# A change to a kernel

A Trainium2 kernel in raw Bass. Each change is traced through the code before it is run; then its result is given, and at the end why.

## The inputs

From the reference program:

~~~python
D_MODEL = 1024
BATCH = 1
SEQ = 256
DEPTH = 2
CTX_LEN = 256
GRID_W = 64
MIX_WIDTH = D_MODEL
A_WIDTH = MIX_WIDTH // 2
A_GROUPS = 4
A_GROUP_CH = A_WIDTH // A_GROUPS
A_CHUNK = 128
NA_HEADS = 8
NA_HEAD_DIM = (MIX_WIDTH - A_WIDTH) // NA_HEADS
NA_WIDTH = NA_HEADS * NA_HEAD_DIM
NA_WIN_ROWS = 8
NA_WIN_COLS = 16
O_NA_Q = 2 * A_WIDTH
O_NA_K = O_NA_Q + NA_WIDTH
O_NA_V = O_NA_K + NA_WIDTH
AB_IN_WIDTH = O_NA_V + NA_WIDTH
FN_WIDTH = MIX_WIDTH // 2
FN_GROUPS = 4
FN_GROUP_CH = FN_WIDTH // FN_GROUPS
GLA_HEADS = 4
GLA_VAL_WIDTH = MIX_WIDTH - FN_WIDTH
GLA_KEY_WIDTH = GLA_VAL_WIDTH // 2
GLA_DK = GLA_KEY_WIDTH // GLA_HEADS
GLA_DV = GLA_VAL_WIDTH // GLA_HEADS
GLA_LOW_RANK = 16
GLA_GATE_TEMP = 16.0
GLA_CHUNK = 64
O_Q = FN_WIDTH
O_K = O_Q + GLA_KEY_WIDTH
O_V = O_K + GLA_KEY_WIDTH
O_G = O_V + GLA_VAL_WIDTH
O_A = O_G + GLA_VAL_WIDTH
CD_IN_WIDTH = O_A + 2 * GLA_LOW_RANK
FFN_HIDDEN = -(-8 * D_MODEL // (3 * 256)) * 256
ROPE_BASE = 10000.0
RMS_EPS = 1e-6
def setup_inputs(seed=0):
    out = dict(first_inputs(seed))
    for name, value in second_inputs(seed + 1).items():
        if name != "x":
            out[name + "_2"] = value
    return out
def setup_inputs(seed=0):
    import zlib
    import numpy as np
    out = dict(_drawn_inputs(seed))
    spreads = {}
    factors = {'ab_sgu_norm_w': 4.17,
     'ab_sgu_b': 4.471,
     'ab_rel_bias': 4.228,
     'cd_decay_b_fwd': 5.575,
     'cd_decay_b_bwd': 6.329,
     'cd_head_norm_w': 4.107,
     'ev_ckv_gain_2': 6.802,
     'ev_sinks_2': 52.553,
     'od_pe_k_2': 37.632,
     'od_pe_v_2': 4.453}
    for name, (base, spread) in spreads.items():
        noise = np.random.default_rng([zlib.crc32(name.encode()), seed]).standard_normal(out[name].shape)
        drawn = base * np.exp(spread * noise) if base else spread * noise
        out[name] = jnp.asarray(drawn.astype(out[name].dtype))
    for name, factor in factors.items():
        out[name] = (out[name] * factor).astype(out[name].dtype)
    return out
~~~

## The kernel

This version passes the check below. Parts that the changes do not touch are left out, as marked.

~~~python
from contextlib import ExitStack
import itertools
import math
import numpy as np
import concourse.bass as bass
from concourse import mybir
F32 = mybir.dt.float32
U32 = mybir.dt.uint32
F32R = mybir.dt.float32r
BF16 = mybir.dt.bfloat16
ALU = mybir.AluOpType
ACT = mybir.ActivationFunctionType
AX_X = mybir.AxisListType.X
P = 128
D = 1024
DC = D // P
SEQ = 256
# ... lines 18 to 20 left out
FC = FFN // P
# ... lines 22 to 28 left out
TILES = 16
SLOT = TILES * P
RING = 6
# ... lines 32 to 53 left out
SLOTS_ADA = 16 * DC // TILES
# ... lines 55 to 63 left out
SLOTS_FFN = FC * 3 * DC // TILES
SLOTS_MOE = EXPERTS * (FE // P) * 3 * DC // TILES
SLOTS_EXPERT = SLOTS_MOE // EXPERTS
FFN_AT = [SLOTS_ADA + 10 + 4]
# ... lines 68 to 74 left out
    def up(self, name, n=1):
        self.count[name] = self.count.get(name, 0) + n
        v = self.count[name]
        return v + self.i * self.per[name] if self.i is not None and name in self.per else v
    def enter(self, i, per):
        self.i, self.per, self.before = i, per, dict(self.count)
# ... lines 81 to 86 left out
def build(nc, stream, ada_stream, c_rows, small, x_t, ctx_t, mem_t, ab_bias, sgu, t5_bias, band_bias, cmp_bias, out):
    with ExitStack() as ctx:
        def sb(name, cols, dt=F32):
            return ctx.enter_context(nc.sbuf_tensor(name, [P, cols], dt))
        sems = {}
        def sem(name):
            if name not in sems:
                sems[name] = ctx.enter_context(nc.semaphore(name))
            return sems[name]
# ... lines 96 to 101 left out
        arena_part = sb("arena_part", ARENA, F32R)
# ... lines 103 to 117 left out
        h_part = hs_part[:, :].rearrange("p (c t) -> p c t", c=DC)
        modv = mod[:, :].rearrange("p (l n s) -> p l n s", l=2, n=48)
        scalev = mod_scale[:, :].rearrange("p (l m c s) -> p l m c s", l=2, m=2, c=DC)
        def small_at(name, pattern=None, **dims):
            a, w = COL[name]
            v = consts[:, a:a + w]
            return v.rearrange(pattern, **dims) if pattern else v
        ident, ones = small_at("ident"), small_at("ones")
        neg_sinks = neg_sink[:, :].rearrange("p (g i) -> p g i", g=2)
        def area(at, cols, pattern=None, **dims):
            assert at + cols <= ARENA, (at, cols)
            v = arena[:, at:at + cols]
            return v.rearrange(pattern, **dims) if pattern else v
        def part_area(at, cols, pattern=None, **dims):
            v = arena_part[:, at:at + cols]
            return v.rearrange(pattern, **dims) if pattern else v
# ... lines 134 to 166 left out
        ab_high = part_area(11264, 4096, "p (c t) -> p c t", c=DC)
        mixed_high = part_area(2048, 4096, "p (c t) -> p c t", c=DC)
        ab_slot_high = {AB_AT + n: part_area(15360 + SLOT * (n % 2), SLOT) for n in range(10)}
        out_slot_high = {AB_AT + 10 + n: part_area(at, SLOT) for n, at in enumerate((10240, 6144, 0, 6144))}
        sq_out = area(8192, DC * TT, "p (c t) -> p c t", c=DC)
        in_high = part_area(0, 4096, "p (c t) -> p c t", c=DC)
        act_buf = area(17408, 512)
        act_low = part_area(4096, 2048, "p (f t) -> p f t", f=FB)
        act_high = part_area(6144, 2048, "p (f t) -> p f t", f=FB)
        down_acc = area(8192, 4096, "p (c t) -> p c t", c=DC)
        silu_buf = [area(12288 + 512 * i, 512) for i in range(2)]
        slot_high = [part_area(13312 + SLOT * i, SLOT) for i in range(2)]
        next_high = part_area(10240, DC * SEQ, "p (c t) -> p c t", c=DC)
        cd_high = part_area(6144, DC * TT, "p (c t) -> p c t", c=DC)
        lowrank_high, lowrank_low = (part_area(12288 + 256 * i, 256, "p (c n) -> p c n", c=DC) for i in range(2))
        def next_slot_high(j, slots, at=8192):
            first = FFN_AT[j] + SLOTS_FFN
            highs = {first + 1 + i: slot_high[(first + i) % 2] for i in range(slots - 1)}
            return highs | {first: part_area(at, SLOT)}
# ... lines 186 to 194 stand in the diff
            GA += cols
            return area(GA - cols, cols, pattern, **dims)
        fT = ga(1024, "p (g t) -> p g t", g=4)
# ... lines 198 to 233 left out
        q_oT = area(0, 2048, "p (c t) -> p c t", c=8)
        kcT, vcT, ksT, kwT = (area(2048 + 256 * i, 256) for i in range(4))
        vs_vw = area(3072, 512, "p (t e) -> p t e", t=2)
# ... lines 237 to 245 stand in the diff
                      hv[:, 4:8, SEQ:TT].rearrange("p (t j) e -> p t j e", t=2)]
        x_tok_high = part_area(0, 2048, "p (t e) -> p t e", t=2)
        x_tok_low = part_area(2048, 2048, "p (t e) -> p t e", t=2)
        x_e_high, x_e_low = (hs_part[:, at:at + 2048].rearrange("p (c s) -> p c s", c=DC) for at in (0, 2048))
        acc_high, acc_low = part_area(4096, 1024), part_area(5120, 1024)
        e_high = [part_area(6144 + 512 * i, 512, "p (f s) -> p f s", f=FB) for i in range(2)]
        e_low = [part_area(7168 + 512 * i, 512, "p (f s) -> p f s", f=FB) for i in range(2)]
        e_silu = [area(8192 + 512 * i, 512) for i in range(2)]
        e_hid = [area(9216 + 512 * i, 512) for i in range(2)]
        pick_T = part_area(10240, 512, "p (e t) -> p e t", e=2)
        slot_gate = area(10752, 2)
        pick = part_area(11264, 512, "p (t s) -> p t s", t=2)
        moe_high = [part_area(12288 + SLOT * i, SLOT) for i in range(RING)]
# ... lines 259 to 277 left out
        def moe_slot(n):
            r = (FIRST + n) % RING
            return slice(r * SLOT, (r + 1) * SLOT), moe_high[r]
# ... lines 281 to 292 left out
        class Book(Tally):
# ... lines 294 to 331 left out
            def freed(self, turn):
                return free(self._turn(turn)[0]), self._nth(turn) + 1
            def all_freed(self, first, n):
                return [self.freed(t) for t in range(max(first, first + n - BANKS), first + n)]
# ... lines 336 to 353 left out
        class Weights:
# ... lines 355 to 362 left out
            def tiles(self, n=1):
# ... lines 364 to 383 left out
        def products(book, w, n_out, rhs, cols, kc=DC, ready=None, after=None):
# ... lines 385 to 411 left out
        def token_products(book, w, lhs, tiles, n=2, cols=512):
# ... lines 413 to 424 left out
        def keep_busy(book, n, cols=SEQ):
# ... lines 426 to 441 left out
        def sum_pe(book, name, at, cols, chunks=DC):
# ... lines 443 to 460 left out
        def rstd_pe(book, cols, busy=0):
# ... lines 462 to 464 left out
        def root_act(book, cols, eps_at, n=D):
            b = book.next_bank()
            book.eng.wait_ge(full(b), book.filled())
            nc.scalar.activation(rstd[:, 0:cols // 4], PS[b][:, 0:cols // 4], ACT.Sqrt,
                                 bias=small_at("eps")[:, eps_at:eps_at + 1], scale=1.0 / n).then_inc(free(b), 1)
# ... lines 470 to 481 left out
        def squares_act(book, cols, ready, sq=None):
# ... lines 483 to 579 left out
        def norm_act(book, n, highs=None, sq=None, before=None):
# ... lines 581 to 605 left out
            nc.scalar.activation(mean[:, :], PS[b][:, 0:SEQ // 4], ACT.Identity, scale=1.0 / D).then_inc(free(b), 1)
            book.turn += 1
            book.eng.wait_ge(*book.freed(book.turn - 1))
            nc.scalar.activation(rstd[:, 0:SEQ // 4], rstd[:, 0:SEQ // 4], ACT.Sqrt,
                                 bias=small_at("eps")[:, 1:2], scale=1.0 / D).then_inc(sem("deviation"), 1)
# ... lines 611 to 613 left out
            if highs is None:
                for c in range(DC):
                    scaled_act(book, c == DC - 1, last)
                    nc.scalar.activation(xv[:, c, X2], xv[:, c, X2], ACT.Identity, bias=biases[c])\
                        .then_inc(sem("ln_ready"), 1)
# ... lines 619 to 623 left out
            def shift_stream():
                for c in range(DC):
                    book.eng.wait_ge(sem("in_split"), book.up("in_split"))
                    nc.scalar.activation(xv[:, c, X2], xv[:, c, X2], ACT.Identity, bias=biases[c])\
                        .then_inc(sem("ln_ready"), 1)
            return shift_stream
        def norm_dve(book, n, evict, ahead, add, between=None, highs=None):
# ... lines 631 to 644 left out
            for c in LATE:
                ahead(c, guess).then_inc(sem("begun"), 1)
            begun = book.up("begun", 2)
# ... lines 648 to 658 left out
            book.eng.wait_ge(sem("begun"), begun)
# ... lines 660 to 711 left out
        def ln_pe(book, ready, at=X2):
# ... lines 713 to 725 left out
        def ln_act(book, n, at=X2):
# ... lines 727 to 729 left out
            nc.scalar.activation(mean[:, :], PS[b][:, 0:SEQ // 4], ACT.Identity, scale=1.0 / D).then_inc(free(b), 1)
# ... lines 731 to 741 left out
            for c in range(DC):
                scaled_act(book, c == DC - 1, last)
                nc.scalar.activation(xv[:, c, at], xv[:, c, at], ACT.Identity,
                                     bias=small_at("ln_b")[:, n * DC + c:n * DC + c + 1]).then_inc(sem("ln_ready"), 1)
# ... lines 746 to 758 left out
        def split_slot(book, n, i, used=None, per=RING, highs=None, cols=SLOT):
            if used is not None:
                book.eng.wait_ge(sem("slots_used"), used if i is None else used + i * per)
            landed = 16 * (n // RING + 1)
            book.eng.wait_ge(sem(f"slot_landed{n % RING}"), landed if i is None else landed + i * (16 * per // RING))
            at = slice(n % RING * SLOT, n % RING * SLOT + cols)
            high = (highs[n] if highs else slot_high[n % 2])[:, 0:cols]
            round_dve(book, high, ring[:, at])
            low_dve(ring_part[:, at], ring[:, at], high).then_inc(sem("slot_split"), 1)
        def slot_high_act(book, n, highs, fresh=False, used=None):
            if not fresh:
                book.eng.wait_ge(sem("slots_used"), n if used is None else used)
            book.eng.wait_ge(sem(f"slot_landed{n % RING}"), 16 * (n // RING + 1))
            nc.scalar.activation(highs[n], ring[:, n % RING * SLOT:(n % RING + 1) * SLOT], ACT.Copy)\
                .then_inc(sem("slot_rounded"), 1)
        def slot_low_dve(book, n, highs):
            at = slice(n % RING * SLOT, (n % RING + 1) * SLOT)
            book.eng.wait_ge(sem("slot_rounded"), book.up("slot_rounded"))
            low_dve(ring_part[:, at], ring[:, at], highs[n]).then_inc(sem("slot_split"), 1)
        def next_slots_act(book, j, highs, back=DC + 1):
# ... lines 779 to 794 left out
                book.eng.wait_ge(sem("slot_rounded"), book.up("slot_rounded"))
# ... lines 796 to 803 left out
        def mixed_low_dve(book, high, n, highs):
            for c in range(DC):
                book.eng.wait_ge(sem("mixed_high"), book.up("mixed_high"))
                low_dve(h_part[:, c, X2], hv[:, c, X2], high[:, c, :]).then_inc(sem("mixed_split"), 1)
# ... lines 808 to 845 left out
        def ln_act_split(book, n, high=None):
# ... lines 847 to 850 left out
            nc.scalar.activation(mean[:, :], PS[b][:, 0:SEQ // 4], ACT.Identity, scale=1.0 / D).then_inc(free(b), 1)
# ... lines 852 to 866 left out
            def shift_stream():
                for c in range(DC):
                    book.eng.wait_ge(sem("in_split"), book.up("in_split"))
                    nc.scalar.activation(xv[:, c, X2], xv[:, c, X2], ACT.Identity, bias=biases[c])\
                        .then_inc(sem("ln_ready"), 1)
# ... lines 872 to 912 left out
        def split_products(book, w, n_out, high, low, cols, highs, ready="in_split", after=None):
            pair = []
            for n in range(2):
                pair.append(book.next_bank())
                book.eng.wait_ge(free(pair[-1]), book.emptied())
            for k in range(DC):
                book.eng.wait_ge(sem(ready), book.up(ready))
                for n, b in enumerate(pair):
                    m = split_product(book, w, PS[b][:, 0:cols], high[:, k, 0:cols], low[:, k, 0:cols],
                                      k == 0, k == DC - 1, tile=n * DC + k, highs=highs)
                    if k == DC - 1:
                        m.then_inc(full(b), 1)
            w.t += TILES
            if after:
                for n in range(2):
                    after(n, book.turn - 2 + n)
            more_split_products(book, w, n_out - 2, high, low, cols, highs, after)
        def more_split_products(book, w, n_out, high, low, cols, highs, after=None):
            for n in range(n_out):
                b = book.next_bank()
                book.eng.wait_ge(free(b), book.emptied())
                for k in range(DC):
                    m = split_product(book, w, PS[b][:, 0:cols], high[:, k, 0:cols], low[:, k, 0:cols],
                                      k == 0, k == DC - 1, highs=highs)
                m.then_inc(full(b), 1)
                if after:
                    after(n + 2, book.turn - 1)
        def split_token_products(book, w, high, low, tiles, highs, n=2, cols=512):
            banks = []
            for t in range(tiles):
                banks.append(book.next_bank())
                book.eng.wait_ge(free(banks[-1]), book.emptied())
            per = DC // n
            for k in range(DC):
                r, j = w.t // TILES, k % per
                if j == 0:
                    book.eng.wait_ge(sem("slot_split"), book.up("slot_split"))
                w_high = highs[r][:, j * cols:(j + 1) * cols]
                w_low = ring_part[:, r % RING * SLOT + j * cols:r % RING * SLOT + (j + 1) * cols]
                for t, b in enumerate(banks):
                    x_high, x_low = (x[:, k, t * P:(t + 1) * P] for x in (high, low))
                    m = nc.tensor.matmul(PS[b][:, 0:cols], x_high, w_high, start=k == 0, stop=False)
                    if j == 0 and t == 0:
                        m.then_inc(sem("slots_used"), 1)
                    nc.tensor.matmul(PS[b][:, 0:cols], x_high, w_low, start=False, stop=False)
                    m = nc.tensor.matmul(PS[b][:, 0:cols], x_low, w_high, start=False, stop=k == DC - 1)
                    if k == DC - 1:
                        m.then_inc(full(b), 1)
                if j == per - 1:
                    w.t += TILES
        def ffn_block_pe(book, w, low, cols, nf, first_use=False, after=None):
# ... lines 964 to 1009 left out
        def ffn_block_act(book, cols, nf, down_turns=DC):
# ... lines 1011 to 1018 left out
        def ffn_block_dve(book, cols, nf, n, i, ahead, between=None, final=None, chunks=DC):
# ... lines 1020 to 1050 left out
        def ffn_pe(book, w, low, cols, after=None):
# ... lines 1052 to 1060 left out
        def ffn_act(book, cols, before_rest=None, rest_turns=DC):
# ... lines 1062 to 1068 left out
        def ffn_begin_dve(book, j, cols, more=None, clear=True, at=(1, 4)):
# ... lines 1070 to 1077 left out
        def ffn_dve(book, j, cols, keep, final=None, in_loop=None, in_rest=None):
# ... lines 1079 to 1104 left out
        def score_at(n, cols, skip=0):
            at = AT + STEP // 2 * (n % 6) + skip
            return area(at, cols)
# ... lines 1108 to 1149 left out
        def attention_act(book, steps):
            for what, a in order(len(steps)):
                st = steps[a]
                units = st["units"]
                if what == "S":
# ... lines 1155 to 1157 left out
                    for u, unit in enumerate(units):
# ... lines 1159 to 1161 left out
                        for n in range(u * per, u * per + per):
# ... lines 1163 to 1165 left out
                            ins = nc.scalar.activation(segs[:, n, :], src, ACT.Exp,
                                                       bias=att_stats[:, a % 3, 0, n:n + 1],
                                                       scale=st["scale"] if unit["direct"] is not None else -1.0,
# ... lines 1169 to 1175 left out
                elif what == "T":
                    for u, unit in enumerate(units):
# ... lines 1178 to 1182 left out
                        dst = pt_buf[unit["n"] % 4] if st["keep"] is None else st["keep"][u]
                        nc.scalar.activation(dst[:, 0:cols], PS[b][:, 0:cols], ACT.Copy).then_inc(free(b), 1)
                elif st["outs"]:
                    b = book.fill(out_bank(a))
                    book.eng.wait_ge(full(b), book.filled())
                    if st["late"]:
                        for dst, out, factor in st["outs"]:
                            nc.scalar.activation(dst, factor, ACT.Copy).then_inc(sem("out_factor"), 1)
# ... lines 1191 to 1194 left out
        def attention_dve(book, steps):
# ... lines 1196 to 1203 left out
                book.eng.wait_ge(sem("dve_step"), book.up("dve_step"))
            def scale(a):
# ... lines 1206 to 1215 left out
                    nc.vector.tensor_reduce(total, segs, AX_X, ALU.add).then_inc(sem("dve_step"), 1)
# ... lines 1217 to 1220 left out
                nc.vector.reciprocal(r, total).then_inc(sem("dve_step"), 1)
# ... lines 1222 to 1225 left out
                    nc.vector.tensor_tensor(rg, rg, gate, ALU.mult).then_inc(sem("dve_step"), 1)
# ... lines 1227 to 1266 left out
                            ins.then_inc(sem("dve_step"), 1)
                            step_done()
                            nc.vector.tensor_scalar(least, least, st["scale"], None, ALU.mult)\
# ... lines 1270 to 1280 left out
                            ins.then_inc(sem("dve_step"), 1)
# ... lines 1282 to 1308 left out
        def step(a, units, n, seg, scale, outs, extra=0, gate=None, mask=None, sink=None, joint=False, keep=None,
# ... lines 1310 to 1312 left out
            used = whole_seg[:, :, 0:seg + 1] if sink is not None else whole_seg[:, :, 0:seg]
# ... lines 1314 to 1474 left out
        def _(pe):
# ... lines 1476 to 1679 left out
            begun = turns[3:]
            tiles = [w.tiles(TILES)[0] for _ in range(2)]
# ... lines 1682 to 1728 left out
            tiles = [w.tiles()[0] for _ in range(DC)]
            for t in range(2):
                for k in range(DC):
                    m = nc.tensor.matmul(PS[b][:, t * P:(t + 1) * P], xv[:, k, t * P:(t + 1) * P], tiles[k],
                                         start=k == 0, stop=k == DC - 1)
            m.then_inc(full(b), 1)
            def small_token_products(name, n):
                b = bk.next_bank()
                pe.wait_ge(free(b), bk.emptied())
                sw = small_at(name, "p (c n) -> p c n", c=DC)
                for t in range(2):
                    for k in range(DC):
                        m = nc.tensor.matmul(PS[b][:, t * n:(t + 1) * n], xv[:, k, t * P:(t + 1) * P], sw[:, k, :],
                                             start=k == 0, stop=k == DC - 1)
                m.then_inc(full(b), 1)
            small_token_products("w_idx", 8)
# ... lines 1745 to 1753 left out
            for taken in bk.all_freed(bk.turn - 19, 16):
# ... lines 1755 to 1767 left out
            for taken in bk.all_freed(bk.turn - 24, 8):
# ... lines 1769 to 1785 left out
            normed(lambda after: split_products(bk, w, DC, ev_mixed, h_part, SEQ, ev_out_high, ready="mixed_split",
                                                after=after), sq_ev)
            def cross(n):
                keep_busy(bk, 1)
                products(bk, w, 4, x_x, SEQ, ready=lambda k: pe.wait_ge(sem("ln_ready"), bk.up("ln_ready")))
                for taken in bk.all_freed(bk.turn - 4, 4):
                    pe.wait_ge(*taken)
                outs = attention_pe(bk, cross_steps(n // 3))
                normed(lambda after: out_products(h_x, 1, outs, 4, after))
            cross(0)
            bk.up("ln_ready", 8)
            keep_busy(bk, 2)
# ... lines 1798 to 1807 stand in the diff
                b = bk.next_bank()
                pe.wait_ge(free(b), bk.emptied())
                for q in range(32):
                    s, jj, r = q // TILES, q % TILES, 32 * (q % 4)
                    m = nc.tensor.matmul(PS[b][r:r + 32, 0:P], blk[:, kv, q, :], parts[s][:, jj * P:(jj + 1) * P],
                                         start=q < 4, stop=q >= 28)
# ... lines 1814 to 1826 stand in the diff
            for g in range(2):
                m = nc.tensor.matmul(PS[b][half(g), 0:15], small_at("w2_k"), hid[0][:, g, 0:15], start=True, stop=True)
            m.then_inc(full(b), 1)
            b = bk.next_bank()
            pe.wait_ge(free(b), bk.emptied())
            for j in range(4):
                for g in range(2):
# ... lines 1834 to 1839 stand in the diff
            normed(lambda after: split_products(bk, w, DC, od_mixed, h_part, SEQ, od_out_high, ready="mixed_split",
                                                after=after))
            cross(3)
# ... lines 1843 to 1848 left out
            for k in range(DC):
                pe.wait_ge(sem("ln_ready"), bk.up("ln_ready"))
                for t, b in enumerate(pair):
# ... lines 1852 to 1871 left out
            low_done = bk.all_freed(bk.turn - 5, 4)
            x_turns = []
            def gather():
                pe.wait_ge(sem("picked"), bk.up("picked"))
                x_turns.clear()
                for n, b in enumerate(GATHER_BANKS):
# ... lines 1878 to 2019 left out
        def _(act):
            bk = Book(act)
            def to(dst, func=ACT.Copy, rows=slice(0, P), cols=TT, scale=1.0):
                b = bk.next_bank()
                act.wait_ge(full(b), bk.filled())
                nc.scalar.activation(dst, PS[b][rows, 0:cols], func, scale=scale).then_inc(free(b), 1)
# ... lines 2026 to 2059 left out
            nc.scalar.activation(stats[:, 20:24], stats[:, 16:20], ACT.Sqrt, bias=small_at("eps")[:, 0:1],
                                 scale=1.0 / 512).then_inc(sem("v_root"), 1)
# ... lines 2062 to 2125 left out
            for d in range(2):
                for c in range(2):
# ... lines 2128 to 2131 left out
                    nc.scalar.activation(s, s, ACT.Exp, scale=-1.0).then_inc(sem("act_step"), 1)
                    act.wait_ge(sem("act_step"), bk.up("act_step"))
                    nc.scalar.activation(s, s, ACT.Ln, bias=1.0).then_inc(sem("log_ready"), 1)
            for d in range(2):
                for c in range(2):
# ... lines 2137 to 2142 left out
                    nc.scalar.activation(decay[:, d, c, :], lastb, ACT.Exp, scale=1 / 16).then_inc(sem("exp_b"), 1)
# ... lines 2144 to 2171 left out
            next_slots_act(bk, 1, ev_slot_high)
# ... lines 2173 to 2175 left out
            for c in range(DC):
# ... lines 2177 to 2180 left out
                nc.scalar.activation(next_high[:, c, :], xv[:, c, X2], ACT.Copy).then_inc(sem("in_high"), 1)
# ... lines 2182 to 2187 left out
            for c in range(4):
                to(q_bT[:, c, :], cols=SEQ, scale=64 ** -0.5)
# ... lines 2190 to 2196 left out
            for h in range(8):
                to(q_lat[:, h, :], cols=SEQ, scale=64 ** -0.5)
            for n in range(16):
                if n >= 2:
                    act.wait_ge(sem("score_added"), n - 1)
                to(relu_buf[n % 2], ACT.Relu, cols=SEQ, scale=64 ** -0.5)
# ... lines 2203 to 2209 left out
            def split_high(n, i=None):
                v = (FIRST + n) // RING + 1
                act.wait_ge(sem(f"slot_landed{(FIRST + n) % RING}"),
                            16 * v if i is None else 16 * v + i * (16 * SLOTS_MOE // RING))
# ... lines 2214 to 2221 left out
                        split_high(slot)
                return norm_act(bk, n, in_high if n == 1 else None)
            bk.up("in_split", 6 * DC)
# ... lines 2225 to 2239 stand in the diff
            cross(4)
            bk.turn += 2
            for t in range(2):
# ... lines 2243 to 2247 left out
            def gathered():
                for n, b in enumerate(GATHER_BANKS):
                    bk.fill(b)
                    act.wait_ge(full(b), bk.filled())
                    dst = (x_e_high if n < 4 else x_e_low)[:, 2 * (n % 4):2 * (n % 4) + 2, :]
                    nc.scalar.activation(dst.rearrange("p c s -> p (c s)"), PS[b][:, :], ACT.Copy)\
# ... lines 2254 to 2267 left out
            with nc.scalar.Fori(0, times) as i:
# ... lines 2269 to 2282 left out
                def down_high(e, n):
                    b = bk.fill(4 + n)
                    act.wait_ge(full(b), bk.filled())
                    nc.scalar.activation(acc_high[:, n * 512:(n + 1) * 512], PS[b][:, :], ACT.Copy,
                                         scale=slot_gate[:, e:e + 1]).then_inc(sem("acc_high"), 1)
# ... lines 2288 to 2312 left out
        def _(dve):
            bk = Book(dve)
            def to(dst, rows=slice(0, P), cols=TT):
                b = bk.next_bank()
                dve.wait_ge(full(b), bk.filled())
                nc.vector.tensor_copy(dst, PS[b][rows, 0:cols]).then_inc(free(b), 1)
# ... lines 2319 to 2327 left out
                nc.vector.tensor_tensor(values, values, biases, ALU.add).then_inc(sem("dve_step"), 1)
                dve.wait_ge(sem("dve_step"), bk.up("dve_step"))
# ... lines 2330 to 2370 left out
            nc.vector.reciprocal(stats[:, 20:24], stats[:, 20:24]).then_inc(sem("dve_step"), 1)
            dve.wait_ge(sem("dve_step"), bk.up("dve_step"))
# ... lines 2373 to 2406 left out
            for c in range(DC):
                dve.wait_ge(sem("mixed_high"), bk.up("mixed_high"))
                low_dve(h_part[:, c, :], hv[:, c, :], mixed_high[:, c, :]).then_inc(sem("mixed_split"), 1)
# ... lines 2410 to 2519 left out
                dve.wait_ge(sem("dve_step"), bk.up("dve_step"))
                nc.vector.tensor_tensor(x, x, rope_tmp[:, c, :], ALU.add).then_inc(sem("dve_step"), 1)
                dve.wait_ge(sem("dve_step"), bk.up("dve_step"))
# ... lines 2523 to 2527 left out
                    nc.vector.scalar_tensor_tensor(z, z, 0.0, soft[:, d, c, :], ALU.min, ALU.subtract).then_inc(sem("dve_step"), 1)
                    dve.wait_ge(sem("dve_step"), bk.up("dve_step"))
# ... lines 2530 to 2554 left out
            for d in range(2):
                for c in range(2):
                    run = running[:, d, c, :]
                    bk.turn += d
                    for part in range(2):
# ... lines 2560 to 2566 left out
                        for k, n in enumerate(steps[:n_steps]):
                            kv = PS[banks[n % 2]][:, (n // 2) * P:(n // 2 + 1) * P]
# ... lines 2569 to 2580 left out
                                ins.then_inc(sem("dve_step"), 1)
                                dve.wait_ge(sem("dve_step"), bk.up("dve_step"))
# ... lines 2583 to 2599 left out
                        ins.then_inc(sem("dve_step"), 1)
                        dve.wait_ge(sem("dve_step"), bk.up("dve_step"))
# ... lines 2602 to 2636 left out
            split_ev(7, SLOT // 2)
# ... lines 2638 to 2665 left out
                    nc.vector.max(top8[:, t, :], src).then_inc(sem("dve_step"), 1)
                    dve.wait_ge(sem("dve_step"), bk.up("dve_step"))
                    nc.vector.match_replace(wk, top8[:, t, :], src, -3e38).then_inc(sem("dve_step"), 1)
                    dve.wait_ge(sem("dve_step"), bk.up("dve_step"))
                nc.vector.tensor_tensor(wk, wk, s, ALU.is_equal).then_inc(sem("dve_step"), 1)
                dve.wait_ge(sem("dve_step"), bk.up("dve_step"))
                nc.vector.tensor_scalar(wk, wk, NEG, None, ALU.mult).then_inc(sem("dve_step"), 1)
                dve.wait_ge(sem("dve_step"), bk.up("dve_step"))
            bk.turn += 6
            nc.vector.tensor_scalar(neg_sink[:, :], small_at("sinks"), -1.0, None, ALU.mult)\
                .then_inc(sem("dve_step"), 1)
            dve.wait_ge(sem("dve_step"), bk.up("dve_step"))
            dve.wait_ge(sem("bias_landed"), 48)
            attention_dve(bk, dsa_steps())
            for n in range(2):
                split_slot(bk, EV_OUT + n, None, highs=ev_out_high)
# ... lines 2682 to 2693 left out
            def keep_x(c):
                if c == 0:
                    dve.wait_ge(sem("ln_ready"), 2 * DC)
# ... lines 2697 to 2699 left out
                return nc.vector.tensor_tensor(xv[:, c, X2], xv[:, c, X2], PS[b][:, X2], ALU.add)
            def level_x(c, guess):
                return nc.vector.tensor_tensor(xv[:, c, X2], xv[:, c, X2], PS[guess][:, X2], ALU.subtract)
# ... lines 2703 to 2726 stand in the diff
                    win = bass.AP(part.tensor, part.offset, [list(part.ap[0]), [1, 32], [16, 15]])
                    emb = small_at(pe_name)[half(g), :].rearrange("p (q z) -> p q z", z=1)
# ... lines 2729 to 2745 stand in the diff
            b = bk.next_bank()
            dve.wait_ge(full(b), bk.filled())
            for j in range(4):
# ... lines 2749 to 2755 stand in the diff
            def split_low(n):
                dve.wait_ge(sem("moe_high"), bk.up("moe_high"))
                where, high = moe_slot(n)
# ... lines 2759 to 2770 left out
                nc.vector.max(top_l[:, t, :], logits[:, t, :]).then_inc(sem("dve_step"), 1)
            for t in range(2):
                dve.wait_ge(sem("dve_step"), bk.up("dve_step"))
                ins = nc.vector.max_index(whole[:, 8 * t:8 * t + 8], top_l[:, t, :], logits[:, t, :])
            ins.then_inc(sem("dve_step"), 1)
            nc.vector.tensor_tensor(stats[:, 32:34], top_l[:, :, 1], top_l[:, :, 0], ALU.subtract)\
                .then_inc(sem("top_gap"), 1)
            dve.wait_ge(sem("dve_step"), bk.up("dve_step"))
            nc.vector.tensor_copy(top_i[:, :, :].rearrange("p t e -> p (t e)"), whole[:, 0:16]).then_inc(sem("dve_step"), 1)
            dve.wait_ge(sem("dve_step"), bk.up("dve_step"))
# ... lines 2781 to 2783 left out
            ins.then_inc(sem("dve_step"), 1)
            dve.wait_ge(sem("dve_step"), bk.up("dve_step"))
# ... lines 2786 to 2814 left out
            ins.then_inc(sem("dve_step"), 1)
# ... lines 2816 to 2822 left out
            dve.wait_ge(sem("dve_step"), bk.up("dve_step"))
            dve.wait_ge(*bk.freed(bk.turn - 1))
            nc.vector.tensor_scalar(passes_f[:, 1:2], passes_f[:, 0:1], float(P) + 0.5, float(EXPERTS),
                                    ALU.is_ge, ALU.mult).then_inc(sem("dve_step"), 1)
            dve.wait_ge(sem("dve_step"), bk.up("dve_step"))
# ... lines 2828 to 2836 left out
            nc.vector.tensor_scalar(w1, e, 1.0, None, ALU.add).then_inc(sem("dve_step"), 1)
            dve.wait_ge(sem("dve_step"), bk.up("dve_step"))
            nc.vector.reciprocal(w1, w1).then_inc(sem("dve_step"), 1)
            dve.wait_ge(sem("dve_step"), bk.up("dve_step"))
            nc.vector.tensor_tensor(w2, e, w1, ALU.mult).then_inc(sem("dve_step"), 1)
            dve.wait_ge(sem("dve_step"), bk.up("dve_step"))
# ... lines 2843 to 2846 left out
            ins.then_inc(sem("dve_step"), 1)
            dve.wait_ge(sem("dve_step"), bk.up("dve_step"))
# ... lines 2849 to 2854 left out
            dve.wait_ge(sem("ln_ready"), 5 * DC)
# ... lines 2856 to 2969 left out
        def _(sp):
# ... lines 2971 to 3000 left out
            sp.wait_ge(sem("ln_ready"), LN_EVENTS)
            sp.dma_start(out.rearrange("p (c t) -> p c t", c=DC), xv[:, :, SEQ:TT]).then_inc(sem("out_stored"), 16)
            sp.wait_ge(sem("out_stored"), 16)
def _by_column(w):
    k, n = w.shape
    return w.reshape(k // P, P, n // P, P).transpose(2, 0, 1, 3).reshape(-1, P, P)
def _by_row(w):
    k, n = w.shape
    return w.reshape(k // P, P, n // P, P).transpose(0, 2, 1, 3).reshape(-1, P, P)
# ... lines 3010 to 3029 left out
def _paired(n, apart):
    return np.concatenate([np.arange(64) + 64 * h for i in range(apart) for h in (i, i + apart)])[:n]
# ... lines 3032 to 3043 left out
def _constants():
# ... lines 3045 to 3065 left out
    c["tri"] = np.concatenate([(m <= l) & same, (m >= l) & same], 1)
    c["chunk_start"] = np.broadcast_to(np.arange(TT) % 64 != 0, (P, TT))
    c["expert_id"] = np.broadcast_to(np.arange(EXPERTS), (P, EXPERTS))
    c["cmp_row_ok"] = np.arange(P)[:, None] + P * np.arange(2)[None, :] >= 31
# ... lines 3070 to 3074 left out
def _small(i):
# ... lines 3076 to 3084 left out
    s["decay_b"] = np.concatenate([_chunked(i["cd_decay_b_fwd"]), _chunked(i["cd_decay_b_bwd"])], 1)
# ... lines 3086 to 3088 left out
    s["w_gates"] = _rows(i["od_w_in_2"][0][:, 1792:1840])
# ... lines 3090 to 3096 left out
    s["pe_k"], s["pe_v"] = (np.concatenate([i[n][0].T] * 2) for n in ("od_pe_k_2", "od_pe_v_2"))
# ... lines 3098 to 3102 left out
def _layout(i):
    ada = np.stack([i["ada_w"][l][:, n * P:(n + 1) * P].T for l, n in ADA_CHUNKS])
    c_rows = np.broadcast_to(np.concatenate([i["c"][0], i["c_ctx"]])[None, :], (P, 2 * D))
    def mem(l):
        return [_by_column(i["xa_w_k_2"][l]), _by_row(i["xa_w_v_2"][l])]
    w = i["ab_w_in"][0]
    tiles = [_by_row(i["ada_w"][0][:, 0:2048]), _by_column(w[:, 0:512]), _by_row(w[:, 512:1024]),
             _by_column(w[:, 1024:2048]), _by_row(w[:, 2048:2560])]
    tiles.append(_by_column(i["ab_w_out"][0]))
    tiles += _ffn_tiles(i["ffn_w_gate"][0], i["ffn_w_up"][0], i["ffn_w_down"][0])
    w = i["cd_w_in"][0]
    tiles += [_by_column(w[:, 0:1024]), _by_column(w[:, 1536:2048]), _by_row(w[:, 1024:1536])]
    tiles += mem(1)
    tiles.append(_by_column(i["cd_w_out"][0]))
    tiles += _ffn_tiles(i["ffn_w_gate"][1], i["ffn_w_up"][1], i["ffn_w_down"][1])
    w = i["ev_w_in_2"][0]
    q_b = w[:, 1224:1736][:, _paired(512, 4)]
    tiles.append(_by_column(np.concatenate(
        [w[:, 0:1152], w[:, 1152:1216], w[:, 1152:1216], q_b, w[:, 1736:1864]], 1)))
    tiles.append(_by_row(w[:, 1864:1992]))
    tiles += mem(0)
    w = i["ev_w_out_2"][0]
    tiles.append(_by_column(np.concatenate([w[0:512], w[512:1024][_paired(512, 4)]])))
    def cross(l):
        return [_by_column(i["xa_w_q_2"][l]), _by_column(i["xa_w_o_2"][l])]
# ... lines 3128 to 3139 stand in the diff
        tiles += _moe_tiles(i["moe_w_gate_2"][0, e], i["moe_w_up_2"][0, e], i["moe_w_down_2"][0, e])
    stream = np.empty((N_SLOTS, P, TILES, P), np.float32)
    flat, at = stream.transpose(0, 2, 1, 3), 0
    for part in tiles:
# ... lines 3144 to 3153 left out
    sgu = np.concatenate([i["ab_sgu_w"][0].transpose(2, 0, 1).reshape(P, -1),
# ... lines 3155 to 3163 left out
    arrays = [stream.reshape(N_SLOTS, P, SLOT), ada, c_rows, _small(i), turned(i["x"][0]), turned(i["ctx"][0]),
# ... lines 3165 to 3180 left out
~~~

## The check

Each version is built for the chip and then run in the instruction-level simulator with its race detector on. The run must end, and the outputs must be finite and agree with the reference within bounds. A version can fail by a data race, a semaphore race, a deadlock, NaN or inf, wrong values, a read of memory that it has not written, or a refusal by the build. The simulator fills memory that was never written with NaN and refuses most reads of bytes that still belong to an earlier tile.

## Change 1, to the kernel above

~~~diff
--- before.py
+++ after.py
@@ -186,9 +186,12 @@
         cd_slot_high = next_slot_high(0, 8, 10240)
         EV_OUT, OD_OUT = FFN_AT[2] - 8, FFN_AT[2] + SLOTS_FFN + 11
         ev_out_high = {EV_OUT + n: part_area(at, SLOT) for n, at in enumerate((0, 4352, 13312, 0))}
-        od_out_high = {OD_OUT + n: part_area(at, SLOT) for n, at in enumerate((8192, 10240, 15360, 8192))}
+        od_out_high = {OD_OUT + n: part_area(at, SLOT) for n, at in enumerate((8192, 6144, 15360, 8192))}
         ev_mixed, od_mixed = (part_area(at, DC * SEQ, "p (c t) -> p c t", c=DC) for at in (6400, 13312))
-        ev_slot_high, od_slot_high = next_slot_high(1, 8), next_slot_high(2, 7)
+        ev_slot_high = next_slot_high(1, 8)
+        OD_AT = FFN_AT[2] + SLOTS_FFN
+        od_slot_high = {OD_AT: part_area(8192, SLOT)}
+        od_slot_high |= {OD_AT + n: slot_high[(OD_AT + 1 + i) % 2] for i, n in enumerate((1, 2, 7, 8, 9, 10))}
         GA = 0
         def ga(cols, pattern=None, **dims):
             nonlocal GA
@@ -237,9 +240,9 @@
         blk = area(3584, 2048, "p (v q n) -> p v q n", v=2, q=32)
         hid = [area(5632 + 32 * i, 32, "p (g n) -> p g n", g=2) for i in range(2)]
         kcmpT = area(5696, 16)
-        v_cmp = area(6208, 512, "p (j g e) -> p j g e", j=4, g=2)
+        v_cmp = area(3584, 512, "p (j g e) -> p j g e", j=4, g=2)
         gates = area(5856, 96, "p (t e) -> p t e", t=2)
-        quarters = [area(5952 + P * i, P) for i in range(2)]
+        quarters = [area(4096 + 1024 * i, P) for i in range(2)]
         xq = area(0, 1024, "p (c t) -> p c t", c=4)
         mem_keys = [area(10272, 1024, "p (c t) -> p c t", c=4), hv[:, 0:4, SEQ:TT]]
         mem_values = [area(11296, 1024, "p (t e) -> p t e", t=2).rearrange("p t (j e) -> p t j e", j=2),
@@ -1798,10 +1801,8 @@
             normed(lambda after: ffn_pe(bk, w, h_part, SEQ, after))
             marks["od_split"] = bk.count["slot_split"]
             keep_busy(bk, 1)
-            split_products(bk, w, 12, next_high, h_part, SEQ, od_slot_high)
-            split_token_products(bk, w, next_high, h_part, 2, od_slot_high, n=1, cols=2 * P)
-            pe.wait_ge(sem("ln_ready"), bk.up("ln_ready", DC))
-            small_token_products("w_gates", 48)
+            split_products(bk, w, 6, next_high, h_part, SEQ, od_slot_high)
+            quarters_taken = []
             for kv in range(2):
                 pe.wait_ge(sem("windows_ready"), bk.up("windows_ready"))
                 parts = w.slots(2)
@@ -1814,13 +1815,18 @@
                     if jj == 0:
                         m.then_inc(sem("slots_used"), 1)
                 m.then_inc(full(b), 1)
+                quarters_taken.append(bk.freed(bk.turn - 1))
+            more_split_products(bk, w, 2, next_high, h_part, SEQ, od_slot_high)
+            hidden_taken = []
             for kv in range(2):
-                pe.wait_ge(*bk.freed(bk.turn - 2))
+                pe.wait_ge(*quarters_taken[kv])
                 b = bk.next_bank()
                 pe.wait_ge(free(b), bk.emptied())
                 nc.tensor.matmul(PS[b][:, 0:32], quarters[kv], small_at("fold"), start=True, stop=True)\
                     .then_inc(full(b), 1)
-            for taken in bk.all_freed(bk.turn - 2, 2):
+                hidden_taken.append(bk.freed(bk.turn - 1))
+            more_split_products(bk, w, 2, next_high, h_part, SEQ, od_slot_high)
+            for taken in hidden_taken:
                 pe.wait_ge(*taken)
             b = bk.next_bank()
             pe.wait_ge(free(b), bk.emptied())
@@ -1834,6 +1840,10 @@
                     m = nc.tensor.matmul(PS[b][32 * j:32 * j + 15, g * 64:(g + 1) * 64], hid[1][:, g, 0:15],
                                          small_at("w2_v"), start=True, stop=True)
             m.then_inc(full(b), 1)
+            pe.wait_ge(sem("ln_ready"), bk.up("ln_ready", DC))
+            small_token_products("w_gates", 48)
+            more_split_products(bk, w, 2, next_high, h_part, SEQ, od_slot_high)
+            split_token_products(bk, w, next_high, h_part, 2, od_slot_high, n=1, cols=2 * P)
             for taken in bk.all_freed(bk.turn - 8, 8):
                 pe.wait_ge(*taken)
             attention_pe(bk, nsa_steps())
@@ -2225,15 +2235,20 @@
             shift_stream = cross(1)
             ffn_act(bk, SEQ, shift_stream, rest_turns=0)
             norm_act(bk, 2, next_high, before=lambda: next_slots_act(bk, 2, od_slot_high, 5))()
-            for c in range(8):
+            bk.turn += 2
+            for c in range(4):
                 to(q_oT[:, c, :], cols=SEQ, scale=64 ** -0.5)
-            bk.turn += 4 + 2
-            to(gates[:, :, :].rearrange("p t e -> p (t e)"), ACT.Sigmoid, cols=96)
             for kv in range(2):
                 to(quarters[kv], cols=P)
+            for c in range(4, 6):
+                to(q_oT[:, c, :], cols=SEQ, scale=64 ** -0.5)
             for kv in range(2):
                 to(hid[kv].rearrange("p g n -> p (g n)"), ACT.Gelu_apprx_tanh, cols=32)
+            for c in range(6, 8):
+                to(q_oT[:, c, :], cols=SEQ, scale=64 ** -0.5)
             bk.turn += 2
+            to(gates[:, :, :].rearrange("p t e -> p (t e)"), ACT.Sigmoid, cols=96)
+            bk.turn += 2 + 2
             attention_act(bk, nsa_steps())
             mixed_act(bk, od_mixed)
             norm_act(bk, 3)
@@ -2703,24 +2718,16 @@
             ffn_dve(bk, 2, SEQ, keep_x)
             marks["od_rounded"] = bk.up("slot_rounded", 2) - 1
             norm_dve(bk, 2, final_x, level_x, final_x, None, next_high)
-            def split_od(n):
-                at = FFN_AT[2] + SLOTS_FFN + n
-                if n == 2:
+            def split_od(n, begun=None):
+                if begun is None:
                     dve.wait_ge(sem("slot_split"), marks["od_split"] + 2)
-                split_slot(bk, at, None, used=at if n > 2 else None, highs=od_slot_high)
+                split_slot(bk, OD_AT + n, None, used=None if begun is None else OD_AT + begun + 1, highs=od_slot_high)
             split_od(2)
-            nc.vector.memset(v_cmp[:, :, :, :], 0.0)
-            nc.vector.memset(score_at(0, 512), 0.0)
             nc.vector.memset(blk[:, :, :, :], 0.0).then_inc(sem("blk_cleared"), 1)
-            bk.turn += 8
-            for n in range(3, 6):
-                split_od(n)
-            to(kcT, cols=SEQ)
-            split_od(6)
-            for dst in (vcT, ksT, kwT):
+            for dst in (kcT, vcT):
                 to(dst, cols=SEQ)
             for kv, (src, pe_name) in enumerate(((kcT, "pe_k"), (vcT, "pe_v"))):
-                dve.wait_ge(*bk.freed(bk.turn - 4 + kv))
+                dve.wait_ge(*bk.freed(bk.turn - 2 + kv))
                 dve.wait_ge(sem("blk_cleared"), 1)
                 for g in range(2):
                     part = src[half(g), :]
@@ -2729,17 +2736,14 @@
                     m = nc.vector.tensor_tensor(blk[half(g), kv, :, 16 * g:16 * g + 15], win,
                                                 emb.broadcast_to([64, 32, 15]), ALU.add)
                 m.then_inc(sem("windows_ready"), 1)
-            for t in range(2):
-                to(vs_vw[:, t, :], cols=2 * P)
-            dve.wait_ge(*bk.freed(bk.turn))
-            bk.turn += 1
-            nc.vector.memset(score_at(2, 512), 0.0)
-            for t in range(2):
-                g0 = gates[:, t, 0:48:3]
-                nc.vector.tensor_scalar(g0, g0, small_at("cmp_row_ok")[:, t:t + 1], None, ALU.mult).then_inc(sem("dve_step"), 1)
-                dve.wait_ge(sem("dve_step"), bk.up("dve_step"))
-            split_slot(bk, OD_OUT, None, highs=od_out_high)
-            bk.turn += 4
+            split_od(7, begun=2)
+            split_od(8, begun=3)
+            bk.turn += 4 + 2
+            dve.wait_ge(*bk.freed(bk.turn - 2))
+            nc.vector.memset(v_cmp[:, :, :, :], 0.0).then_inc(sem("dve_step"), 1)
+            dve.wait_ge(sem("dve_step"), bk.up("dve_step"))
+            bk.turn += 2 + 2 + 2
+            split_od(9, begun=8)
             b = bk.next_bank()
             dve.wait_ge(full(b), bk.filled())
             nc.vector.tensor_copy(kcmpT[:, 0:15], PS[b][:, 0:15]).then_inc(free(b), 1)
@@ -2749,7 +2753,21 @@
                 rows = slice(32 * j, 32 * j + 15)
                 ins = nc.vector.tensor_copy(v_cmp[rows, j, :, :].rearrange("p g e -> p (g e)"), PS[b][rows, 0:P])
             ins.then_inc(free(b), 1)
+            split_od(10, begun=9)
+            dve.wait_ge(*bk.freed(bk.turn))
+            bk.turn += 1
+            for t in range(2):
+                g0 = gates[:, t, 0:48:3]
+                nc.vector.tensor_scalar(g0, g0, small_at("cmp_row_ok")[:, t:t + 1], None, ALU.mult).then_inc(sem("dve_step"), 1)
+                dve.wait_ge(sem("dve_step"), bk.up("dve_step"))
+            split_slot(bk, OD_OUT, None, highs=od_out_high)
+            for dst in (ksT, kwT):
+                to(dst, cols=SEQ)
             split_slot(bk, OD_OUT + 1, None, highs=od_out_high)
+            for t in range(2):
+                to(vs_vw[:, t, :], cols=2 * P)
+            for t in range(2):
+                nc.vector.memset(score_at(2 * t, 512), 0.0)
             attention_dve(bk, nsa_steps())
             between = mixed_low_dve(bk, od_mixed, OD_OUT, od_out_high)
             norm_dve(bk, 3, *mixed_ops(), between)
@@ -3128,12 +3146,13 @@
     tiles += cross(0)
     tiles += _ffn_tiles(i["ff_w_gate_2"][0], i["ff_w_up_2"][0], i["ff_w_down_2"][0])
     w = i["od_w_in_2"][0]
-    tiles.append(_by_column(np.concatenate(
-        [w[:, 0:1024][:, _paired(1024, 8)], w[:, 1024:1280], w[:, 1280:1408], w[:, 1536:1664]], 1)))
-    tiles.append(_by_row(np.concatenate([w[:, 1408:1536], w[:, 1664:1792]], 1)))
+    q = w[:, 0:1024][:, _paired(1024, 8)]
+    tiles.append(_by_column(np.concatenate([w[:, 1024:1280], q[:, 0:512]], 1)))
     for n in ("od_w1_k_2", "od_w1_v_2"):
         w1 = i[n][0].reshape(32, 64, P)
         tiles.append(np.concatenate([w1, w1], 1))
+    tiles.append(_by_column(np.concatenate([q[:, 512:1024], w[:, 1280:1408], w[:, 1536:1664]], 1)))
+    tiles.append(_by_row(np.concatenate([w[:, 1408:1536], w[:, 1664:1792]], 1)))
     tiles.append(_by_column(i["od_w_out_2"][0][_paired(1024, 8)]))
     tiles += cross(1)
     for e in range(EXPERTS):
~~~

### Trace

1. The diff, hunk by hunk.
 - Layout: `od_out_high` entry 1 moves from 10240 to 6144. `od_slot_high` is now an explicit map for slots OD_AT+0, 1, 2, 7, 8, 9, 10.
 - `v_cmp` moves from 6208 to 3584, and `quarters` from 5952/6080 to 4096/5120.
 - PE: the 12 column products split into 6+2+2+2. The window, fold, kcmp, v_cmp and gate products go between them, and the token products come last.
 - ACT: evictions are reordered over the same banks.
 - DVE: slot splits, evictions and memsets are reordered. `score_at(0)` and `score_at(2)` are now cleared just before `attention_dve`.
 - `_layout`: kc, vc and q0..3 come first, then w1_k and w1_v, then q4..7, ks, kw, then the token weights.

2. Stream against PE. Six columns of 8 tiles fill slots 0..2, and each w1 has 32 tiles (slots 3,4 and 5,6). q4..7, ks and kw fill 7..9, and the row weights (8 x 2 tiles) fill slot 10. PE takes 6 columns, two `w.slots(2)`, 2+2+2 columns, then the token products. The total of 11 matches `OD_OUT = ... + 11`. Weights and consumers agree.

3. Turns, relative to the section start.
 - PE: kc 0, vc 1, q0..3 2..5, window products 6,7, q4,5 8,9, folds 10,11, q6,7 12,13, kcmp 14, v_cmp 15, gates 16, ks/kw 17,18, tokens 19,20.
 - ACT: skips 2, then q 2..5, `quarters` 6,7, q 8,9, `hid` 10,11, q 12,13, skips 14,15, gates 16, skips 4. It ends at 21.
 - DVE: kcT 0, vcT 1, `bk.turn += 4 + 2` gives 8, `2 + 2 + 2` gives 14. Then kcmpT 14, v_cmp 15, gates skipped at 16, ks/kw 17,18, vs_vw 19,20. It ends at 21.
 No bank is emptied by the wrong engine and no full/free count is off.

4. Does the new aliasing inside `blk` hold? `blk` kv 0 is 3584..4608 and kv 1 is 4608..5632.
 - `quarters[0]` (4096..4224) is written after the full bank of turn 6, so the reads of `blk[:, 0]` are over. DVE may still write kv 1, which is disjoint.
 - `quarters[1]` (5120..5248) follows turn 7 in the same way.
 - The `v_cmp` memset (3584..4096) follows `dve.wait_ge(*bk.freed(bk.turn - 2))` with turn 8, that is freed(6). Only `quarters[0]` is live in kv 0, above 4096.
 - The copies into `v_cmp` follow the memset's `dve_step` wait. These aliases close.

5. Fold and hidden waits. `quarters_taken[kv]` is freed(6) or freed(7), and `hidden_taken` is freed(10), freed(11). Both are recorded at `bk.turn - 1` straight after their bank, so PE reads finished ACT output. The final `all_freed(bk.turn - 8, 8)` covers 13..20, which includes kcmpT, v_cmp, gates, ks, kw and vs_vw. q6 at turn 12 precedes q7 on ACT, and the Trainium skill states that queue is strict FIFO.

6. Slot splits. PE consumes `slot_split` in the order 0,1,2,7,8,9,10,OUT, and DVE splits 2,7,8,9,10,OUT in that order. `split_od(7, begun=2)` waits `slots_used >= OD_AT + 3`: slot 2 has begun, so slot 1 is finished. Slot 8 waits for slot 3 begun (2 finished), 9 for slot 8 begun (7 finished), 10 for slot 9 begun (8 finished). The high buffers alternate along 1,2,7,8,9,10, so each wait covers the buffer it overwrites. Landing of slot 10 needs slot 4 used, and slot OUT needs slot 5 used. PE reaches both without the later splits, so no cycle appears.

7. Which of the two high buffers does slot OD_AT+1 get? Old: `highs = {first + 1 + i: slot_high[(first + i) % 2] ...}`, so OD_AT+1 used `slot_high[OD_AT % 2]`. New: `slot_high[(OD_AT + 1 + i) % 2]` with i = 0 gives `slot_high[(OD_AT + 1) % 2]`. The parity has flipped.
 `split_slot` puts ordinary FFN slots at `slot_high[n % 2]`. The last FFN slot, OD_AT-1, therefore sits in `slot_high[(OD_AT - 1) % 2]`, which is the buffer OD_AT+1 now takes. The old map took the buffer of OD_AT-2, already free once OD_AT-1 has begun. The function still used for cd and ev keeps that spacing.

8. When is OD_AT+1 rounded? ACT does it in `norm_act(bk, 2, next_high, before=lambda: next_slots_act(bk, 2, od_slot_high, 5))`, ahead of the normalisation, not in `split_od`. Slot OD_AT's high at 8192..10240 covers the first four 512-column chunks of `down_acc` (8192..12288).
 FC = 22 leaves two hidden chunks for the last block. Its down weights are 2 x 8 = 16 tiles, exactly slot OD_AT-1, so PE could still read that high for output chunks 4..7. An ACT write to the same 2048 columns is then unordered with those reads. The body of `next_slots_act` is left out. The early call and the unchanged argument 5 match a wait sized for the old buffer, and the diff adds no wait for the last FFN slot.

9. `split_od(2)` now writes the other buffer, that of OD_AT-2. It waits for `marks["od_split"] + 2`, so it is later than both rounded slots and harmless.

10. `od_out_high[1]` at 6144..8192: gates end at 5952, and the old `quarters` and `v_cmp` have left. `next_high` at 10240 is read through turn 20, so leaving 10240 is needed, because OD_OUT+1 is split before the vs_vw evictions. Among printed attention buffers nothing lies in 6144..8192. AT and `pt_buf` are left out, so this stays open but looks intended.

11. Score memsets: `nc.vector.memset(score_at(2 * t, 512), 0.0)` twice, no increment, then `attention_dve`. Previously the waited gate multiplies followed them. If the first DVE step writes masked scores into that area, it is a same-engine overlap with no wait. Elsewhere this kernel waits `blk_cleared` and `dve_step` for exactly that pattern. The masked path is left out, so this is only a second possible race. It is of the same kind.

12. Weighing: turns, stream order, `blk` aliasing and later slot reuse are consistent. The flipped parity at OD_AT+1 is a concrete departure and comes first: ACT's early rounding lands on the high half of the last FFN slot while the down products may still read it. The unwaited score memsets rank second. Hidden waits could cover either. The forecast is a data race on the SBUF high buffer.

Verdict before the run: it fails with a data race (chance of passing: 30 in 100).

### Result

The version failed with a data race.

~~~text
RaceCondition: Single-core race (core 0)
WRITE(arena_part) without proper synchronization with prior op READ(arena_part) which is PE instruction #8186, but this WRITE is only synchronized with PE instructions through #8185.
Prior Instruction I-6717 :  PE Matmult out=[dt.float32@bank0_set:[[512, 128], [1, 256]]] in=[dt.float32r@arena_part_set+4096:[[25440, 128], [1, 256]], dt.float32r@arena_part_set+13312:[[25440, 128], [1, 128]]] start_tensor_calc=False stop_tensor_calc=False tile_size=(128, 128) tile_position=(0, 0) 
Current Instruction I-16010 : ACT Activation wait:S[slot_landed2]>=432 out=[dt.float32r@arena_part_set+13312:[[25440, 128], [1, 2048]]] in=[dt.float32@ring_set+4096:[[12288, 128], [1, 2048]], 0, 1, 0] func=ActivationFunctionType.Copy  update:S[slot_rounded]++1
~~~

## Trying a fix

Steps 7 and 8 found it. PE instruction #8186 still reads `slot_high[0]` at 13312 for slot 156. ACT, after `slot_landed2` >= 432, rounds slot 158 (`OD_AT+1`) there. Restoring that map's old parity puts slot 158 at 15360, the buffer of finished slot 155.

~~~diff
--- before.py
+++ after.py
@@ -192,5 +192,5 @@
         OD_AT = FFN_AT[2] + SLOTS_FFN
         od_slot_high = {OD_AT: part_area(8192, SLOT)}
-        od_slot_high |= {OD_AT + n: slot_high[(OD_AT + 1 + i) % 2] for i, n in enumerate((1, 2, 7, 8, 9, 10))}
+        od_slot_high |= {OD_AT + n: slot_high[(OD_AT + i) % 2] for i, n in enumerate((1, 2, 7, 8, 9, 10))}
         GA = 0
         def ga(cols, pattern=None, **dims):
~~~

Slots 1, 7, 9 take 15360 and slots 2, 8, 10 take 13312, so each `begun` wait still covers the slot before. Slot 2 regains its old buffer and wait, and the last token slot again sits at 13312, later `od_mixed`. No count or space changes. The main risk is a hidden second race: the two `score_at` memsets have no increment before `attention_dve`, whose first writes are left out. Chance of passing: 66 in 100.

The patched version failed with a data race.

~~~text
RaceCondition: Single-core race (core 0)
WRITE(arena) without proper synchronization with prior op WRITE(arena) which is DVE instruction #1441, but this WRITE is only synchronized with DVE instructions through #1440.
Prior Instruction I-20013 : DVE Memset out=[dt.float32@arena_set+12472:[[25440, 128], [1, 512]]] mode=Const constant=0 
Current Instruction I-20016 : DVE TensorTensor wait:S[bank_full0]>=78 out=[dt.float32@arena_set+12472:[[25440, 128], [32, 8], [1, 15]]] in=[dt.float32@bank0_set:[[512, 128], [16, 8], [1, 15]], dt.float32@arena_set+24928:[[25440, 128], [16, 8], [1, 15]]] op=AluOpType.add  update:S[bank_free0]++1
~~~

### A second try, on top of the first

The first fault is gone: the message has moved from ACT and PE on `arena_part` to DVE alone on `arena`, the second race step 11 ranked. The memset #1441 writes 512 columns at 12472. The TensorTensor writes eight runs of 15, 32 apart, from 12472, over the same bytes. Its wait on `bank_full0` >= 78 orders it only through DVE instruction #1440, likely the last `vs_vw` copy, whose bank PE awaited. The change moved both `score_at` memsets behind the gate multiplies, whose `dve_step` increments and waits used to cover them, and gave neither an increment. Queue order is not completion. A repair has to supply a counted completion and a wait, or an explicit drain, before `attention_dve`. Doing so on each memset in the loop keeps the moved order and covers `score_at(2)` too; the moved `v_cmp` memset already has its wait.

~~~diff
--- before.py
+++ after.py
@@ -2768,5 +2768,6 @@
                 to(vs_vw[:, t, :], cols=2 * P)
             for t in range(2):
-                nc.vector.memset(score_at(2 * t, 512), 0.0)
+                nc.vector.memset(score_at(2 * t, 512), 0.0).then_inc(sem("dve_step"), 1)
+                dve.wait_ge(sem("dve_step"), bk.up("dve_step"))
             attention_dve(bk, nsa_steps())
             between = mixed_low_dve(bk, od_mixed, OD_OUT, od_out_high)
~~~

Each memset now finishes before DVE goes on, so both score areas are ordered ahead of the attention writes. Each added increment is matched by one `bk.up`, so later `dve_step` targets move with it, and the wait depends only on DVE's own memset, which rules out a new cycle. No space changes. The remaining risk is a further race in the left-out attention lines or around `od_out_high` at 6144. Chance of passing: 84 in 100.

The patched version passed the check.

The pass confirms both repairs together. The old parity keeps OD_AT+1 off the last FFN slot's buffer, and the counted memsets cure the second race; the patched version was not run on a chip. The change's new order stays. No run shows that `score_at(2, 512)` needed a wait of its own: one increment on the last memset and one wait would likely do, as in the kernel's `ins.then_inc` loops, so the first wait gives up a little freedom of order.

## Why change 1 failed

ACT may not overwrite bytes whose PE reads it has not waited for; the message gives this rule. The old map's spacing kept to it. The Trainium skill says that the engines run independently and that unsynchronised access to the same memory is a real hazard.

The second message gives the rule within DVE: overlapping writes need a counted completion or an explicit drain between them. `blk_cleared` and the gates' `dve_step` waits supplied it before.

The trace in hindsight. Steps 7 and 8 decided the first fault: the flipped parity, and ACT's early rounding with no added wait. Step 8 rested on the left-out `next_slots_act` and guessed at reads for "output chunks 4..7". The message names a read of the slot's first 128 columns into bank 0, likely an earlier chunk. The first run settles that no hidden wait covers the last FFN slot.

Step 11 decided the second fault, which the first one hid. The second run bears it out for `score_at(0, 512)`; whether `score_at(2, 512)` would have raced alone was not run. Step 12 ranked the two faults in the order in which they showed, though both were real. The pass settles step 10's doubt about 6144 for the check.

To carry over. When a helper's alternating buffer map is rewritten by hand, compute the first entry's parity with the old and new formula, then check which earlier slot holds that buffer and whether the unchanged wait covers that slot's last read. When a write without an increment is moved, check that a counted completion that covers it, such as the increment of a later instruction of the same engine, is still waited for before the next overlapping access.
